# A change to a kernel

A Trainium2 kernel in Tile. Each change is traced through the code before it is run; then its result is given, and at the end why.

## The reference

~~~python
import math
import jax, jax.numpy as jnp
from jax import lax
import numpy as np
D_MODEL = 2048
BATCH = 1
SEQ = 1024
DEPTH = 1
ATT_HEADS = 8
ATT_QK_DIM = 64
ATT_V_DIM = 2 * ATT_QK_DIM
D_ATT = ATT_HEADS * ATT_V_DIM
D_ATT_QK = ATT_HEADS * 2 * ATT_QK_DIM
Q_BLOCK = 128
D_SSM = D_MODEL // 2
SSM_GROUP = 16
SSM_GROUPS = D_SSM // SSM_GROUP
SSM_STATE = 64
DT_MIN = 1e-3
DT_MAX = 1e-1
IN_SIZES = (D_ATT_QK, D_ATT_QK, D_ATT, D_ATT, D_SSM, D_SSM, D_MODEL, D_MODEL)
N_IN = sum(IN_SIZES)
RMS_EPS = 1e-6
kernel_name = "hybrid_diffattn_s5_gated_block"
def rms_norm(x, gain):
    xf = x.astype(jnp.float32)
    y = xf * lax.rsqrt(jnp.mean(xf * xf, axis=-1, keepdims=True) + RMS_EPS)
    return (y * gain.astype(jnp.float32)).astype(x.dtype)
def lambda_init_fn(layer_idx):
    return 0.8 - 0.6 * math.exp(-0.3 * layer_idx)
def diff_attention(q, k, v, lam):
    bsz, seq = q.shape[0], q.shape[1]
    n_blocks = seq // Q_BLOCK
    scale = ATT_QK_DIM ** -0.5
    q_blocks = q.reshape(bsz, n_blocks, Q_BLOCK, ATT_HEADS, 2, ATT_QK_DIM).swapaxes(0, 1)
    k_pos = jnp.arange(seq)
    def one_block(args):
        q_blk, blk = args
        s = jnp.einsum('bqhcd,bkhcd->bhcqk', q_blk, k).astype(jnp.float32) * scale
        q_pos = blk * Q_BLOCK + jnp.arange(Q_BLOCK)
        causal = k_pos[None, :] <= q_pos[:, None]
        s = jnp.where(causal, s, -jnp.inf)
        p = jax.nn.softmax(s, axis=-1)
        w = p[:, :, 0] - lam * p[:, :, 1]
        return jnp.einsum('bhqk,bkhe->bqhe', w.astype(v.dtype), v)
    out = lax.map(one_block, (q_blocks, jnp.arange(n_blocks)))
    return out.swapaxes(0, 1).reshape(bsz, seq, ATT_HEADS, ATT_V_DIM)
def s5_branch(u, lam_re, lam_im, log_dt, b_re, b_im, c_re, c_im, d_skip, w_glu, b_glu):
    f32 = jnp.float32
    bsz, seq, _ = u.shape
    uf = u.astype(f32).reshape(bsz, seq, SSM_GROUPS, SSM_GROUP)
    dt = jnp.exp(log_dt.astype(f32))[:, None]
    lr = lam_re.astype(f32)
    li = lam_im.astype(f32)
    mag = jnp.exp(lr * dt)
    ab_re = mag * jnp.cos(li * dt)
    ab_im = mag * jnp.sin(li * dt)
    nr = ab_re - 1.0
    ni = ab_im
    den = lr * lr + li * li
    coef_re = (nr * lr + ni * li) / den
    coef_im = (ni * lr - nr * li) / den
    br = b_re.astype(f32)
    bi = b_im.astype(f32)
    bb_re = coef_re[..., None] * br - coef_im[..., None] * bi
    bb_im = coef_re[..., None] * bi + coef_im[..., None] * br
    bu_re = jnp.einsum('bsgc,gpc->bsgp', uf, bb_re)
    bu_im = jnp.einsum('bsgc,gpc->bsgp', uf, bb_im)
    a_re = jnp.broadcast_to(ab_re[None, None], (1, seq, SSM_GROUPS, SSM_STATE))
    a_im = jnp.broadcast_to(ab_im[None, None], (1, seq, SSM_GROUPS, SSM_STATE))
    def combine(e1, e2):
        a1r, a1i, b1r, b1i = e1
        a2r, a2i, b2r, b2i = e2
        return (a2r * a1r - a2i * a1i,
                a2r * a1i + a2i * a1r,
                a2r * b1r - a2i * b1i + b2r,
                a2r * b1i + a2i * b1r + b2i)
    _, _, xs_re, xs_im = lax.associative_scan(combine, (a_re, a_im, bu_re, bu_im), axis=1)
    y = (jnp.einsum('bsgp,gcp->bsgc', xs_re, c_re.astype(f32))
         - jnp.einsum('bsgp,gcp->bsgc', xs_im, c_im.astype(f32)))
    y = y.reshape(bsz, seq, D_SSM) + d_skip.astype(f32) * u.astype(f32)
    y = jax.nn.gelu(y.astype(u.dtype))
    return y * jax.nn.sigmoid(y @ w_glu + b_glu)
def setup_inputs(seed: int = 0) -> dict:
    key = jax.random.key(seed)
    ks = jax.random.split(key, 24)
    f32 = jnp.float32
    L = DEPTH
    def nrm(k, shape, std):
        return jax.random.normal(k, shape, f32) * std
    n_idx = jnp.arange(SSM_STATE, dtype=f32)
    lam_re = -0.5 + nrm(ks[10], (L, SSM_GROUPS, SSM_STATE), 0.01)
    lam_im = math.pi * n_idx[None, None, :] + nrm(ks[11], (L, SSM_GROUPS, SSM_STATE), 0.01)
    log_dt = jax.random.uniform(ks[12], (L, SSM_GROUPS), f32,
                                minval=math.log(DT_MIN), maxval=math.log(DT_MAX))
    return {
        "x": jax.random.normal(ks[0], (BATCH, SEQ, D_MODEL), f32),
        "ln_gain": 1.0 + nrm(ks[1], (L, D_MODEL), 0.02),
        "w_in": nrm(ks[2], (L, D_MODEL, N_IN), D_MODEL ** -0.5),
        "q_norm_gain": 1.0 + nrm(ks[3], (L, ATT_QK_DIM), 0.02),
        "k_norm_gain": 1.0 + nrm(ks[4], (L, ATT_QK_DIM), 0.02),
        "lambda_q1": nrm(ks[5], (L, ATT_QK_DIM), 0.1),
        "lambda_k1": nrm(ks[6], (L, ATT_QK_DIM), 0.1),
        "lambda_q2": nrm(ks[7], (L, ATT_QK_DIM), 0.1),
        "lambda_k2": nrm(ks[8], (L, ATT_QK_DIM), 0.1),
        "subln_gain": 1.0 + nrm(ks[9], (L, ATT_V_DIM), 0.02),
        "ssm_lambda_re": lam_re,
        "ssm_lambda_im": lam_im,
        "ssm_log_dt": log_dt,
        "ssm_b_re": nrm(ks[13], (L, SSM_GROUPS, SSM_STATE, SSM_GROUP), (2.0 * SSM_GROUP) ** -0.5),
        "ssm_b_im": nrm(ks[14], (L, SSM_GROUPS, SSM_STATE, SSM_GROUP), (2.0 * SSM_GROUP) ** -0.5),
        "ssm_c_re": nrm(ks[15], (L, SSM_GROUPS, SSM_GROUP, SSM_STATE), (2.0 * SSM_STATE) ** -0.5),
        "ssm_c_im": nrm(ks[16], (L, SSM_GROUPS, SSM_GROUP, SSM_STATE), (2.0 * SSM_STATE) ** -0.5),
        "ssm_d": 1.0 + nrm(ks[17], (L, D_SSM), 0.1),
        "w_glu": nrm(ks[18], (L, D_SSM, D_SSM), D_SSM ** -0.5),
        "b_glu": nrm(ks[19], (L, D_SSM), 0.01),
        "w_proj_att": nrm(ks[20], (L, D_ATT, D_MODEL), D_ATT ** -0.5),
        "w_proj_ssm": nrm(ks[21], (L, D_SSM, D_MODEL), D_SSM ** -0.5),
        "w_out": nrm(ks[22], (L, D_MODEL, D_MODEL), D_MODEL ** -0.5),
    }
def reference(x, ln_gain, w_in, q_norm_gain, k_norm_gain, lambda_q1, lambda_k1, lambda_q2,
              lambda_k2, subln_gain, ssm_lambda_re, ssm_lambda_im, ssm_log_dt, ssm_b_re,
              ssm_b_im, ssm_c_re, ssm_c_im, ssm_d, w_glu, b_glu, w_proj_att, w_proj_ssm, w_out):
    bsz, seq, _ = x.shape
    splits = [int(s) for s in np.cumsum(IN_SIZES)[:-1]]
    for l in range(DEPTH):
        lam_init = lambda_init_fn(l)
        h = rms_norm(x, ln_gain[l])
        proj = h @ w_in[l]
        q, k, v, z_att, u, z_ssm, g_att, g_ssm = jnp.split(proj, splits, axis=-1)
        q = rms_norm(q.reshape(bsz, seq, ATT_HEADS, 2, ATT_QK_DIM), q_norm_gain[l])
        k = rms_norm(k.reshape(bsz, seq, ATT_HEADS, 2, ATT_QK_DIM), k_norm_gain[l])
        v = v.reshape(bsz, seq, ATT_HEADS, ATT_V_DIM)
        lam = (jnp.exp(jnp.sum(lambda_q1[l].astype(jnp.float32) * lambda_k1[l].astype(jnp.float32)))
               - jnp.exp(jnp.sum(lambda_q2[l].astype(jnp.float32) * lambda_k2[l].astype(jnp.float32)))
               + lam_init)
        attn = diff_attention(q, k, v, lam)
        attn = rms_norm(attn, subln_gain[l]) * (1.0 - lam_init)
        y_att = attn.reshape(bsz, seq, D_ATT) * jax.nn.silu(z_att)
        y_ssm = s5_branch(u, ssm_lambda_re[l], ssm_lambda_im[l], ssm_log_dt[l], ssm_b_re[l],
                          ssm_b_im[l], ssm_c_re[l], ssm_c_im[l], ssm_d[l], w_glu[l], b_glu[l])
        y_ssm = y_ssm.astype(x.dtype) * jax.nn.silu(z_ssm)
        merged = (jax.nn.sigmoid(g_att) * (y_att @ w_proj_att[l])
                  + jax.nn.sigmoid(g_ssm) * (y_ssm @ w_proj_ssm[l]))
        x = x + merged @ w_out[l]
    return x
_drawn_inputs = setup_inputs
def setup_inputs(seed=0):
    import zlib
    import numpy as np
    out = dict(_drawn_inputs(seed))
    spreads = {}
    factors = {'ln_gain': 4.846,
     'q_norm_gain': 8.0,
     'k_norm_gain': 8.0,
     'lambda_q1': 200.0,
     'lambda_q2': 3.864,
     'lambda_k2': 5.941,
     'subln_gain': 38.651,
     'ssm_lambda_re': 64.0,
     'ssm_lambda_im': 61.696,
     'ssm_log_dt': 62.12,
     'ssm_b_re': 64.0,
     'ssm_b_im': 64.0,
     'ssm_c_re': 64.0,
     'ssm_c_im': 64.0,
     'ssm_d': 4.386,
     'b_glu': 186.821}
    for name, (base, spread) in spreads.items():
        noise = np.random.default_rng([zlib.crc32(name.encode()), seed]).standard_normal(out[name].shape)
        drawn = base * np.exp(spread * noise) if base else spread * noise
        out[name] = __import__('jax').numpy.asarray(drawn.astype(out[name].dtype))
    for name, factor in factors.items():
        out[name] = (out[name] * factor).astype(out[name].dtype)
    return out
~~~

## The kernel

This version passes the check below. Parts that the changes do not touch are left out, as marked.

~~~python
import itertools
import math
from contextlib import ExitStack
import concourse.bass as bass
import concourse.tile as tile
from concourse import mybir
from concourse._compat import with_exitstack
from concourse.masks import make_identity
F32 = mybir.dt.float32
F32R = mybir.dt.float32r
I32 = mybir.dt.int32
AF = mybir.ActivationFunctionType
ALU = mybir.AluOpType
AX = mybir.AxisListType
PSUM = bass.MemoryType.PSUM
DRAM = bass.MemoryType.DRAM
P = 128
S = 1024
DM = 2048
H = 8
KT = DM // P
NT = S // P
G = 64
CH = 16
NST = 64
TC = 8
NPAIR = G // 2
NP = 1
WT = 512
TAIL = 3
FILL = (11, 10, 10, 10, 11, 10, 10, 10)
KINDS = (("q", 0, 4), ("k", 4, 8), ("v", 8, 12), ("za", 12, 16), ("u", 16, 20), ("zs", 20, 24),
         ("ga", 24, 32), ("gs", 32, 40))
ORDER = (4, 0, 5, 1, 6, 2, 7, 3)
LAG_T = 3.1
LAG_V = 4.5
LAG_S = 0.6
EPS = 1e-6
PACE = 27
WARM = 56
LAM_INIT = 0.8 - 0.6 * math.exp(-0.3 * 0)
NEG = -1.0e30
C_LNG = 0
C_GQ = C_LNG + KT
C_GK = C_GQ + 1
C_SUB = C_GK + 1
C_BGLU = C_SUB + 1
C_LRE = C_BGLU + 8
C_LIM = C_LRE + NPAIR
C_LDT = C_LIM + NPAIR
C_D = C_LDT + NPAIR
N_SMALL = C_D + NPAIR
@with_exitstack
def hybrid_block(ctx: ExitStack, tc: tile.TileContext, x_t, x_n, w_t, w_v, w_glu, w_pa, w_ps,
                 w_out, small, lams, ssm_bc, out):
    nc = tc.nc
    V, A, Q, T, D = nc.vector, nc.scalar, nc.gpsimd, nc.tensor, nc.sync
    def after(ins, other):
        tc.add_manual_dep(ins.ins, other.ins.name,
                          mybir.DependencyInfo(mybir.DependencyClass.Sync, mybir.DependencyReason.DATA),
                          reason="order of loads")
    const = ctx.enter_context(tc.tile_pool(name="const", bufs=1))
    dram = ctx.enter_context(tc.tile_pool(name="dram", bufs=1, space=DRAM))
# ... lines 64 to 66 left out
    def split(hi, lo, src, eng=None):
        A.activation(hi, src, AF.Copy)
        (eng or V).tensor_tensor(lo, src, hi.bitcast(F32), ALU.subtract)
    def load_w(src, n, eng=None, pool=None):
        pool, bufs = (wps[0], 2) if pool is None else (pool, 4)
        raw = pool.tile([P, n, WT // n], F32, name="w_raw", tag="w_raw", bufs=bufs)
        D.dma_start(raw, src)
        hi = pool.tile([P, n, WT // n], F32R, name="w_hi", tag="w_hi")
        lo = pool.tile([P, n, WT // n], F32R, name="w_lo", tag="w_lo")
        split(hi, lo, raw, eng)
# ... lines 77 to 167 left out
    sel = const.tile([P, 160], F32R, name="sel")
# ... lines 169 to 185 left out
    d_yg = dram.tile([8, P, S], F32, name="d_yg")
# ... lines 187 to 196 left out
    V.memset(sel.bitcast(F32), 0.0)
    V.memset(sel[0:64, 32:33].bitcast(F32), 1.0)
    V.memset(sel[64:128, 33:34].bitcast(F32), 1.0)
    with tc.tile_pool(name="mk", bufs=1) as mk:
# ... lines 201 to 209 left out
    def act_half(pool, loader):
        ah = [pool.tile([P, 512], F32R, name="ah", tag=f"ah{k}") for k in range(8)]
        al = [pool.tile([P, 512], F32R, name="al", tag=f"al{k}") for k in range(8)]
        for k in range(8):
            loader(k, ah[k], al[k])
        return ah, al
    def run(steps):
        for _ in steps:
            pass
    def proj_steps(src, a, ps, eng=None, pool=None):
        ah, al = a
        for k in range(8):
            if k % 4 == 0:
                wh, wl = load_w(src[:, k:k + 4], 4, eng, pool)
            for n, (w, b) in enumerate(((wh, ah), (wh, al), (wl, ah))):
                yield T.matmul(ps, lhsT=w[:, k % 4], rhs=b[k], start=(k == 0 and n == 0),
# ... lines 226 to 228 left out
    def ps_tile(t, ct, a, psum, blocks):
# ... lines 230 to 232 left out
        D.dma_start(z, d_gs[ct, :, tk])
        ah, al = a
        for k in range(8):
            if k % 4 == 0:
                wh, wl = blocks()
            for n, (w, b) in enumerate(((wh, ah), (wh, al), (wl, ah))):
                T.matmul(ps, lhsT=w[:, k % 4], rhs=b[k], start=(k == 0 and n == 0), stop=(k == 7 and n == 2))
                if k < 7 or n < 2:
                    yield 0
        with tc.high_priority():
            V.tensor_tensor(z, z, ps, ALU.mult)
        D.dma_start(d_ps[ct, :, tk], z)
        yield 1
    def branch_weights():
        def blocks():
            for n in range(2 * KT):
                for b in range(2):
                    yield load_w(w_ps[n % KT, :, 4 * b:4 * b + 4], 4, Q if n < 2 * KT - TAIL else V)
        it = blocks()
        queue = [next(it)]
        def take():
            queue.append(next(it, None))
            return queue.pop(0)
        return take
    def finished(src, t):
        def ld(k, hi, lo):
            for d_, s_ in zip((hi, lo), src):
                D.dma_start(d_.bitcast(F32), s_[k, :, t * 512:(t + 1) * 512])
        return ld
    A11, S2, S1, S3, A12, A22, S4 = range(7)
    act = ctx.enter_context(tc.tile_pool(name="act", bufs=1, side="right"))
    with ExitStack() as pa_ctx:
        wp_ctx = ExitStack()
        wp = wp_ctx.enter_context(tc.tile_pool(name="wp", bufs=1, side="right"))
        post = wp_ctx.enter_context(tc.tile_pool(name="post", bufs=1, side="right"))
        hp_ctx = ExitStack()
        hpool = hp_ctx.enter_context(tc.tile_pool(name="hpool", bufs=1))
        acc = pa_ctx.enter_context(tc.tile_pool(name="acc", bufs=4, space=PSUM))
        sps_ctx = ExitStack()
        sps = sps_ctx.enter_context(tc.tile_pool(name="sps", bufs=1, space=PSUM))
        def pair_steps(src, w):
            blocks = []
            for i in range(4):
                raw = wp.tile([P, 512], F32, name="w_raw", tag="w_raw", bufs=5)
                D.dma_start(raw, src[:, i])
                blocks.append(raw)
            b12, b11, b22, b21 = blocks
            def value(x, y):
                t = wp.tile([P, 512], F32, name="value", tag="value", bufs=2)
                V.tensor_tensor(t, x, y, ALU.add)
                return t
            def parts(i, t):
                hi = wp.tile([P, 512], F32R, name="w_hi", tag=f"w_hi{i}")
                lo = wp.tile([P, 512], F32R, name="w_lo", tag=f"w_lo{i}")
                split(hi, lo, t)
                w[i] = (hi, lo)
            parts(A11, b11)
            yield
            t1 = value(b12, b11)
            t2 = value(t1, b22)
            parts(S2, t2)
            yield
            parts(A12, b21)
            yield
            parts(S1, t1)
            yield
            parts(S3, value(b12, b22))
# ... lines 300 to 305 left out
        def load_pair(src):
            w = {}
            run(pair_steps(src, w))
# ... lines 309 to 313 left out
        def set_steps(rows, a, steps):
            hs, ls = a
            one, two = slice(0, 512), slice(512, 1024)
            def parts(i, j, x, g=None):
# ... lines 318 to 320 left out
                if g is None:
                    split(hi, lo, x)
# ... lines 323 to 351 left out
        def build_set(rows, steps):
            a = new_set()
            run(set_steps(rows, a, steps))
# ... lines 355 to 367 left out
        def plain_pair(n, steps):
            src = w_s(n, 0)
            def weights(i):
                raw = wp.tile([P, 512], F32, name="w_raw", tag="w_raw", bufs=5)
                D.dma_start(raw, src[:, i])
                hi, lo = (wp.tile([P, 512], F32R, name=x, tag=f"{x}{3 + i}") for x in ("w_hi", "w_lo"))
                split(hi, lo, raw)
                return hi, lo
            at = {(0, 1): 0, (0, 0): 1, (1, 1): 2, (1, 0): 3}
            out = {(0, 0): 0, (0, 1): 1, (1, 1): 2, (1, 0): 3}
            w = {}
            ps = {o: acc.tile([P, 512], F32, name="acc", tag="acc") for o in ((0, 0), (1, 0), (0, 1), (1, 1))}
            for k, t in ((0, 0), (0, 1), (1, 0), (1, 1)):
                if t == 0:
                    w[k, 0] = weights(at[k, 0])
                blocks = next(steps)
                for c in range(2):
                    if t == 0 and c == 1:
                        w[k, 1] = weights(at[k, 1])
                    for j in range(4):
                        hi, lo = blocks[k, t, j]
                        wh, wl = (x[:, j * P:(j + 1) * P] for x in w[k, c])
                        for m, (x, y) in enumerate(((wh, hi), (wh, lo), (wl, hi))):
                            T.matmul(ps[c, t], lhsT=x, rhs=y, start=(k == 0 and j == 0 and m == 0),
                                     stop=(k == 1 and j == 3 and m == 2), skip_group_check=True)
                    if k == 1:
                        st = post.tile([P, 512], F32, name="ps", tag="p1", bufs=2)
                        A.activation(st, ps[c, t], AF.Copy)
# ... lines 396 to 402 stand in the diff
                c = slice(j * P, (j + 1) * P)
# ... lines 404 to 410 stand in the diff
        def pair(w, a, out11, out21, out22, out12):
            def bank():
                return acc.tile([P, 512], F32, name="acc", tag="acc")
            pa = bank()
            products(pa, A11, a, w, True)
            p1 = post.tile([P, 512], F32, name="p1", tag="p1", bufs=2)
            A.activation(p1, pa, AF.Copy)
            pb = bank()
            products(pb, S2, a, w, True)
            u2 = post.tile([P, 512], F32, name="u2", tag="u2", bufs=2)
            A.activation(u2, pb, AF.Copy)
            finish()
            products(pa, A12, a, w, False)
            out11(pa)
            pc = bank()
# ... lines 426 to 432 stand in the diff
                products(pb, A22, a, w, False)
                out21(pb, p1)
                products(pc, S4, a, w, False)
                out12(pc, u2)
            pending.append(rest)
        def part(n, a, k, w=None):
            def copied(ps):
                st = post.tile([P, 512], F32, name="ps", tag="u3")
                A.activation(st, ps, AF.Copy)
                D.dma_start(d_p[n, 0], st)
            def done(i, op):
                def f(ps, u):
                    V.tensor_tensor(u, ps, u, op)
                    D.dma_start(d_p[n, i], u)
                return f
            pair(w or load_pair(w_s(n, k)), a, copied, done(1, ALU.add), done(2, ALU.subtract),
                 done(3, ALU.subtract))
        def whole(n, a, k, done, qp, rbc=None, w=None):
            at = ((0, 0), (0, 1), (1, 1), (1, 0))
            qs = {}
            if rbc is None:
                for i in range(4):
                    qs[i] = qp.tile([P, 512], F32, name="q", tag="q")
                    D.dma_start(qs[i], d_p[n, i])
            def other(i):
                if i not in qs:
                    c = i // 2
                    q = qp.tile([P, S], F32, name="q", tag="xr", bufs=8)
# ... lines 461 to 483 left out
        rb_ctx = ExitStack()
        rbc = rb_ctx.enter_context(tc.tile_pool(name="rbp", bufs=1, side="right")).tile([P, S], F32, name="rbc")
        xp = rb_ctx.enter_context(tc.tile_pool(name="xp", bufs=1, side="right"))
        def row(pool=xp):
            return pool.tile([P, S], F32, name="xr", tag="xr", bufs=8)
        warm = sps.tile([P, P], F32, name="warm", tag="v")
        for i in range(WARM):
            T.matmul(warm, lhsT=idr, rhs=idr, start=True, stop=True)
        blocks = []
        steps = plain_blocks([row() for _ in range(8)], gain)
        def keep():
            for b in steps:
                blocks.append(b)
# ... lines 497 to 501 left out
        for t in range(NT):
            for i in range(2):
                xn = row()
# ... lines 505 to 511 left out
        T.transpose(rt, rstd, ident)
# ... lines 513 to 516 left out
        def normed(k):
            x = row()
# ... lines 519 to 529 left out
        run(steps)
# ... lines 531 to 542 left out
        rb_ctx.close()
        ssm_ctx = ExitStack()
        par = ssm_ctx.enter_context(tc.tile_pool(name="par", bufs=1, side="right"))
# ... lines 546 to 553 left out
        def params():
            with tc.tile_pool(name="pro2", bufs=1, side="right") as pro:
# ... lines 556 to 637 left out
        sp = ssm_ctx.enter_context(tc.tile_pool(name="sp", bufs=1, side="right"))
        ssm = {}
        def ssm_step(i):
            ct, q = divmod(i, 4)
            if q == 0:
                ut = sp.tile([P, S], F32, name="ut", tag="b2")
                D.dma_start(ut, d_u[ct])
                unat = sp.tile([P, 8, TC, CH], F32, name="unat", tag="b1")
                utv = ut.rearrange("p (c j) -> p j c", j=TC)
                for b in range(2):
                    tp = sps.tile([P, 4, P], F32, name="tp", tag="tr", bufs=2)
                    for j in range(4):
                        T.transpose(tp[:, j], utv[:, TC - 1 - (4 * b + j)], ident)
# ... lines 651 to 655 left out
            ssm_unit(ct, q, ssm["unat"], ynat)
# ... lines 657 to 659 left out
            for b in range(2):
                tp = sps.tile([P, 4, P], F32, name="tp", tag="tr", bufs=2)
                for j in range(4):
                    T.transpose(tp[:, j], ynat[:, 4 * b + j].rearrange("p g c -> p (g c)"), ident)
                A.activation(yt[:, :, 4 * b:4 * b + 4].rearrange("p c j -> p j c"), tp, AF.Copy)
            D.dma_start(d_yg[ct], yt.rearrange("p c j -> p (c j)"))
        def ssm_unit(ct, q, unat, ynat):
            p0 = ct * 4 + q
            pr = slice(p0, p0 + NP)
            tp = sps.tile([P, 2, P], F32, name="tp", tag="tr", bufs=2)
            for g in range(2):
                T.transpose(tp[:, g], unat[:, 2 * q + g].rearrange("p j c -> p (j c)"), ident)
# ... lines 672 to 703 left out
            for r in range(NP):
                for i in range(2):
                    T.transpose(tp[:, r, :, i], bp[:, i, r].rearrange("p j c -> p (j c)"), ident)
# ... lines 707 to 709 left out
            for r in range(NP):
                for i in range(2):
                    T.matmul(gp[:, r], lhsT=bd[:, r, i], rhs=ca[:, i, r, 0:TC].rearrange("p t c -> p (t c)"),
# ... lines 713 to 725 left out
            for g in range(2):
                T.matmul(vp[:, g // 2, g % 2], lhsT=bm[:, g], rhs=u[:, g], start=True, stop=True)
# ... lines 728 to 766 left out
            for r in range(NP):
                for g2 in range(2):
                    g = 2 * r + g2
                    T.matmul(yp[:, r, g2 * P:(g2 + 1) * P], lhsT=sst[:, g], rhs=cm[:, g],
                             start=True, stop=False, skip_group_check=True)
                    T.matmul(yp[:, r, g2 * P:(g2 + 1) * P], lhsT=u[:, g], rhs=kr[:, g],
                             start=False, stop=True, skip_group_check=True)
            ypf = yp.rearrange("p r n -> p (r n)")
            w1 = sp.tile([P, 256], F32, name="w1", tag="ro", bufs=2)
            A.activation(w1, ypf, AF.Square)
            V.tensor_scalar(w1, w1, 0.044715, 1.0, ALU.mult, ALU.add)
            V.tensor_tensor(w1, w1, ypf, ALU.mult)
            A.activation(w1, w1, AF.Sigmoid, scale=2.0 * math.sqrt(2.0 / math.pi))
            V.tensor_tensor(ynat[:, :, 2 * q:2 * q + 2, :].rearrange("p j g c -> p g j c"),
                            w1.rearrange("p (g j c) -> p g j c", g=2, c=CH),
                            yp.rearrange("p r (g j c) -> p (r g) j c", g=2, c=CH), ALU.mult)
        order = [(kind, n) for kind, i, j in KINDS for n in range(i, j) if kind != "u"]
        units = 0
        for i, (_, n) in enumerate(order):
            part(n, a, 1)
            while units < min(NPAIR, (i + 1) * NPAIR / PACE):
                ssm_step(units)
                units += 1
                if units == NPAIR:
                    ssm_ctx.close()
                    xp_ctx = ExitStack()
                    xp = xp_ctx.enter_context(tc.tile_pool(name="xp2", bufs=1, side="right"))
                    rows = [row(xp) for _ in range(8)]
                    for k in range(8):
                        D.dma_start(rows[k], d_x[k])
                    prepare(rows)
        finish()
        w = {}
        a = build_set(rows, pair_steps(w_s(order[0][1], 0), w))
# ... lines 801 to 807 stand in the diff
        n_norms = [0, 0]
# ... lines 809 to 815 stand in the diff
                yield
                tp = sps.tile([P, 4, 32], F32, name="rqp", tag="tr", bufs=2)
                for j in range(4):
                    T.transpose(tp[:, j], y[:, j * P:(j + 1) * P], ident[0:32, 0:32])
                V.tensor_copy(rq[:, :, 4 * t:4 * t + 4].rearrange("p a t -> p t a"), tp[:, :, 0:16])
            V.tensor_scalar(nrq, rq, -1.0, None, ALU.mult)
# ... lines 822 to 833 stand in the diff
        def split_tiles():
            return (stg.tile([P, 512], F32R, name="sh_", tag="sh_"),
                    stg.tile([P, 512], F32R, name="sl_", tag="sl_", bufs=1))
        def evac_q(h, t, st):
            tk = slice(t * 512, (t + 1) * 512)
            hi, lo = split_tiles()
            A.activation(hi, st, AF.Copy, scale=gqk)
            V.scalar_tensor_tensor(lo, st, gqk, hi.bitcast(F32), ALU.mult, ALU.subtract)
            store2([d[h, :, tk] for d in d_qs], hi, lo)
            norms(st, 2 * h, t)
        def evac_k(h, t, st):
            D.dma_start(d_k[h, :, t * 512:(t + 1) * 512], st)
            norms(st, 16 + 2 * h, t)
        def norms_k():
            def load(n):
                h, t = divmod(n, 2)
                st = stg.tile([P, 512], F32, name="ks", tag="ks", bufs=1)
                D.dma_start(st, d_k[h, :, t * 512:(t + 1) * 512])
                rb = stg.tile([P, 512], F32, name="rb", tag="rb", bufs=1)
                for c in range(2):
                    D.dma_start(rb[64 * c:64 * c + 64],
                                d_rk[2 * h + c:2 * h + c + 1, t * 512:(t + 1) * 512].to_broadcast([64, 512]))
                return st, rb
            ahead = load(0)
            for n in range(16):
                yield
                h, t = divmod(n, 2)
                st, rb = ahead
                V.tensor_tensor(st, st, rb, ALU.mult)
                hi, lo = split_tiles()
                split(hi, lo, st)
                store2([d[h, :, t * 512:(t + 1) * 512] for d in d_ks], hi, lo)
                if n < 15:
                    ahead = load(n + 1)
        def evac_v(h, t, st):
            tp = sps.tile([P, 512], F32, name="vt", tag="tr", bufs=2)
            for j in range(4):
                T.transpose(tp[:, j * P:(j + 1) * P], st[:, j * P:(j + 1) * P], ident)
            hi, lo = split_tiles()
            split(hi, lo, tp)
            store2([d[h, :, t * 512:(t + 1) * 512] for d in d_vs], hi, lo)
        def evac_gate(dst, silu, src=None):
            def f(i, t, st):
                if silu:
                    sg = stg.tile([P, 512], F32, name="sg", tag="sq")
                    A.activation(sg, st, AF.Sigmoid)
                    if src is not None:
                        y = stg.tile([P, 512], F32, name="y", tag="ks", bufs=1)
                        D.dma_start(y, src[i, :, t * 512:(t + 1) * 512])
                        V.tensor_tensor(st, st, y, ALU.mult)
                    Q.tensor_tensor(st, st, sg, ALU.mult)
                else:
                    A.activation(st, st, AF.Sigmoid)
                D.dma_start(dst[i, :, t * 512:(t + 1) * 512], st)
            return f
        evacs = {"q": evac_q, "k": evac_k, "v": evac_v, "za": evac_gate(d_za, True), "zs": evac_gate(d_zs, True, d_yg),
                 "ga": evac_gate(d_ga, False), "gs": evac_gate(d_gs, False)}
        first = {kind: i for kind, i, _ in KINDS}
        for i, (kind, n) in enumerate(order):
# ... lines 893 to 905 stand in the diff
        hp_ctx.close()
        sps_ctx.close()
        wp_ctx.close()
        marks = {}
        def head_steps(h):
            n = itertools.count()
            def load(dst, src):
                ins = D.dma_start(dst.bitcast(F32), src)
                i = next(n)
                if h:
                    after(ins, marks[(h - 1) * NT + 1 + i // 2])
            qs, kh, kl, vs = tiles = [], [], [], []
            for c in range(2):
                rows = slice(64 * c, 64 * c + 64)
                q_, k1, k2 = (kq.tile([P, S], F32R, name=n, tag=f"{n}{c}") for n in ("qs", "kh", "kl"))
                for e in range(2):
                    for x, d_ in ((q_, d_qs[e]), (k1, d_ks[0]), (k2, d_ks[1])):
                        load(x[64 * e:64 * e + 64], d_[h, rows])
                        yield tiles
                qs.append(q_)
                kh.append(k1)
                kl.append(k2)
            for n_, d_ in zip(("vh", "vl"), d_vs):
                vs.append(kq.tile([P, NT, P], F32R, name=n_, tag=n_))
                load(vs[-1], d_[h].rearrange("p (t c) -> p t c", c=P))
                yield tiles
        def load_head(h):
            return list(head_steps(h))[-1]
        wps.append(ctx.enter_context(tc.tile_pool(name="wpool", bufs=3)))
        ev = ctx.enter_context(tc.tile_pool(name="ev", bufs=2))
        kq_ctx = ctx.enter_context(ExitStack())
        kq = kq_ctx.enter_context(tc.tile_pool(name="kq", bufs=2))
        gl_ctx = ExitStack()
        gl = gl_ctx.enter_context(tc.tile_pool(name="gl", bufs=2))
        gw = gl_ctx.enter_context(tc.tile_pool(name="gw", bufs=1, side="right"))
        heads = {}
        def first_head():
            for heads[0] in head_steps(0):
                yield
        head0 = first_head()
        def yg_inputs(t):
            def ld(k, hi, lo):
                r = gl.tile([P, 512], F32, name="ya", tag="ya", bufs=4)
                D.dma_start(r, d_yg[k, :, t * 512:(t + 1) * 512])
                split(hi, lo, r)
            return ld
        def gate_weights(ct):
            ws = []
            for b in range(2):
                raw = gw.tile([P, 4, P], F32, name="w_raw", tag="w_raw", bufs=3)
                D.dma_start(raw, w_glu[ct, :, 4 * b:4 * b + 4])
                hi, lo = (gw.tile([P, 4, P], F32R, name=n, tag=n, bufs=4) for n in ("w_hi", "w_lo"))
                split(hi, lo, raw)
                ws.append((hi, lo))
            return ws
        ahead = gate_weights(0)
        ya = [act_half(act, yg_inputs(0)), act_half(gw, yg_inputs(1))]
        for ct in range(8):
            ws, ahead = ahead, gate_weights(ct + 1) if ct < 7 else None
            for t in range(2):
                tk = slice(t * 512, (t + 1) * 512)
                if 2 * ct + t > 1:
                    next(head0, None)
                r = gl.tile([P, 512], F32, name="r", tag="r", bufs=3)
                D.dma_start(r, d_zs[ct, :, tk])
                ps = acc.tile([P, 512], F32, name="pg", tag="acc")
                for k in range(8):
                    wh, wl = (x[:, k % 4] for x in ws[k // 4])
                    for n, (x, y) in enumerate(((wh, ya[t][0][k]), (wh, ya[t][1][k]), (wl, ya[t][0][k]))):
                        T.matmul(ps, lhsT=x, rhs=y, start=(k == 0 and n == 0), stop=(k == 7 and n == 2))
                sg = gl.tile([P, 512], F32, name="sg", tag="sg")
                A.activation(sg, ps, AF.Sigmoid, bias=sm[:, C_BGLU + ct:C_BGLU + ct + 1])
                V.tensor_tensor(r, r, sg, ALU.mult)
                hi, lo = (gl.tile([P, 512], F32R, name=n, tag=n) for n in ("yh", "yl"))
                split(hi, lo, r)
                for d_, s_ in zip(d_ys, (hi, lo)):
                    D.dma_start(d_[ct, :, tk], s_.bitcast(F32))
            if ct == 6:
                ps_weights = branch_weights()
        run(head0)
        gl_ctx.close()
    ac2 = ctx.enter_context(tc.tile_pool(name="ac2", bufs=1, space=PSUM, side="right"))
    sums = const.tile([P, H, NT, 2], F32, name="sums")
    ssq = const.tile([P, H, NT], F32, name="ssq")
    with ExitStack() as at:
        at.enter_context(kq_ctx.pop_all())
        wtp = at.enter_context(tc.tile_pool(name="wtp", bufs=1))
        pex = at.enter_context(tc.tile_pool(name="pex", bufs=2))
        osp = at.enter_context(tc.tile_pool(name="osp", bufs=2))
        tiny = at.enter_context(tc.tile_pool(name="tiny", bufs=6))
        ssp = at.enter_context(tc.tile_pool(name="ssp", bufs=2, space=PSUM))
        tps = at.enter_context(tc.tile_pool(name="tps", bufs=1, space=PSUM))
        def weights(i, h, tt, ld):
            qs, kh, kl, _ = ld
# ... lines 1000 to 1008 left out
            for c in range(2):
                for b in range(0, w, 512):
                    n = min(512, w - b)
                    for m, kk in enumerate((kh[c], kl[c])):
                        T.matmul(sc[c][:, b:b + n], lhsT=qs[c][:, tt * P:(tt + 1) * P],
                                 rhs=kk[:, b:b + n], start=(m == 0), stop=(m == 1 and b + n < w),
                                 skip_group_check=True)
                T.matmul(sc[c][:, w - P:w], lhsT=idr, rhs=maskr, start=False, stop=True,
                         skip_group_check=True)
# ... lines 1018 to 1029 left out
        def transpose_w(tt, w, wt):
            t = tt % 4
            for j0 in range(0, tt + 1, 4):
                n = min(4, tt + 1 - j0)
                tp = tps.tile([P, 4, P], F32, name="tp", tag="tp", bufs=2)
                for j in range(n):
                    T.transpose(tp[:, j], w[:, (j0 + j) * P:(j0 + j + 1) * P], ident)
                split(wt[0][:, j0:j0 + n, t * P:(t + 1) * P], wt[1][:, j0:j0 + n, t * P:(t + 1) * P],
                      tp[:, 0:n])
        def values(h, qb, wt, ld):
            nk = 4 * qb + 4
            vh, vl = ld[3]
            wth, wtl = wt
            op = tps.tile([P, 512], F32, name="op", tag="op")
            for j in range(nk):
                q0 = max(0, j - 4 * qb) * P
                for m, (v_, w_) in enumerate(((vh, wth), (vh, wtl), (vl, wth))):
                    T.matmul(op[:, q0:], lhsT=v_[:, j], rhs=w_[:, j, q0:],
                             start=(j == 0 and m == 0), stop=(j == nk - 1 and m == 2),
                             skip_group_check=True)
# ... lines 1050 to 1059 left out
        def sums_of(h, qb, sq):
            sm_ = tps.tile([P, 4, 2], F32, name="osm", tag="op")
            for t in range(4):
                T.matmul(sm_[:, t], lhsT=sq[:, t * P:(t + 1) * P], rhs=ones2, start=True, stop=True)
            V.tensor_copy(ssq[:, h, 4 * qb:4 * qb + 4], sm_[:, :, 0])
        late = []
        def put(i, f):
            late.append((i, f))
            late.sort(key=lambda a: a[0])
        def drain(i):
            while late and late[0][0] <= i:
                late.pop(0)[1]()
        at_step, turn, own = [0.0], [0], [False]
        def filler_bank():
            turn[0] ^= 1
            if ended:
                return bank(ssp, "s")() if turn[0] else bank(ac2)()
            own[0] = bool(turn[0]) and (at_step[0] < NT - 2 or not 0.2 < at_step[0] % NT < 4.3)
            return bank(tps, "op")() if own[0] else bank(ac2)()
        def filler():
            psa0 = act_half(act, finished(d_ys, 0))
            for ct in range(KT):
                yield from ps_tile(0, ct, psa0, filler_bank, ps_weights)
            psa.append(act_half(act, finished(d_ys, 1)))
            for ct in range(KT - TAIL):
                yield from ps_tile(1, ct, psa[0], filler_bank, ps_weights)
# ... lines 1086 to 1088 left out
        def feed(n):
            owed[0] += n
            while owed[0] > 0:
# ... lines 1092 to 1099 left out
        def give_bank():
            while own[0]:
                owed[0] -= 1
                step()
        with tc.manual_schedule(engines={T.engine}):
            for h in range(H):
                ld = heads.get(h) or load_head(h)
                wts = [[wtp.tile([P, 4 * qb + 4, 512], F32R, name=n, tag=f"{n}{qb}") for n in ("wth", "wtl")]
                       for qb in range(2)]
                for n, tt in enumerate(ORDER):
                    i = h * NT + n
                    qb = tt // 4
                    w = weights(i, h, tt, ld)
                    q = FILL[n]
                    put(i + LAG_T, lambda a=(tt, w, wts[qb]): transpose_w(*a))
                    if tt % 4 == 3:
                        def vals(i=i, h=h, qb=qb, wt=wts[qb], ld=ld):
                            give_bank()
                            sq = values(h, qb, wt, ld)
# ... lines 1119 to 1128 left out
            ended.append(1)
            while late:
                feed(6)
                late.pop(0)[1]()
# ... lines 1133 to 1142 left out
        T.transpose(fp, fr.rearrange("p h t -> p (h t)"), ident)
# ... lines 1144 to 1146 left out
    prp = ctx.enter_context(tc.tile_pool(name="prp", bufs=2))
    mg = ctx.enter_context(tc.tile_pool(name="mg", bufs=1))
    po = ctx.enter_context(tc.tile_pool(name="po", bufs=5, space=PSUM))
    ac3 = ctx.enter_context(tc.tile_pool(name="ac3", bufs=2, space=PSUM))
    wp2 = ctx.enter_context(tc.tile_pool(name="wp2", bufs=4))
    def pa_inputs(t, pool):
        tk = slice(t * 512, (t + 1) * 512)
        late = []
        def ld(k, hi, lo):
            r = prp.tile([P, 512], F32, name="pr", tag="pr", bufs=4)
            D.dma_start(r, d_o[k, :, tk])
            f = prp.tile([P, 512], F32, name="pf", tag="pf", bufs=3)
            D.dma_start(f, d_f[k:k + 1, tk].to_broadcast([P, 512]))
            V.tensor_tensor(r, r, f, ALU.mult)
            late.append((hi, lo, r))
            if k:
                split(*late[k - 1])
            if k == 7:
                split(*late[k])
        return act_half(pool, ld)
    halves = [pa_inputs(0, mg)]
    for ct in range(KT - TAIL, KT):
        run(ps_tile(1, ct, psa[0], bank(ac2), ps_weights))
    halves.append(pa_inputs(1, act))
    for t in range(2):
        tk = slice(t * 512, (t + 1) * 512)
        mh, ml = [], []
        for ct in range(KT):
            ps = ac3.tile([P, 512], F32, name="pc", tag="pc")
            mark = list(proj_steps(w_pa[ct], halves[t], ps, None, wp2))[0]
            z = ev.tile([P, 512], F32, name="z", tag="z")
            D.dma_start(z, d_ga[ct, :, tk])
            r = prp.tile([P, 512], F32, name="r", tag="r")
            D.dma_start(r, d_ps[ct, :, tk])
            V.tensor_tensor(z, z, ps, ALU.mult)
            V.tensor_tensor(r, r, z, ALU.add)
            mh.append(mg.tile([P, 512], F32R, name="mh", tag=f"mh{ct}"))
            ml.append(mg.tile([P, 512], F32R, name="ml", tag=f"ml{ct}"))
            split(mh[ct], ml[ct], r)
        for cb in range(4):
            ps = [po.tile([P, 512], F32, name="o", tag="o") for _ in range(4)]
            for k in range(KT):
                wh, wl = load_w(w_out[cb, :, k:k + 1], 1, None, wp2)
                for i in range(4):
                    tt = slice(i * P, (i + 1) * P)
                    for n, (a, w) in enumerate(((mh, wh), (mh, wl), (ml, wh))):
                        T.matmul(ps[i], lhsT=a[k][:, tt], rhs=w[:, 0],
# ... lines 1194 to 1200 left out
def layout(np, inputs):
# ... lines 1202 to 1207 left out
    d["x_t"] = x.T.reshape(KT, P, S).transpose(1, 0, 2)
# ... lines 1209 to 1221 left out
    d["w_glu"] = tiles(f["w_glu"][0])
# ... lines 1223 to 1225 left out
    def pairs(a):
# ... lines 1227 to 1230 left out
    dd = f["ssm_d"][0].reshape(NPAIR, 32).T
    dd = np.concatenate([dd, dd, dd, dd], axis=0)
    d["small"] = np.concatenate([
        f["ln_gain"][0].reshape(KT, P).T, rep(f["q_norm_gain"][0][:, None]),
        rep(f["k_norm_gain"][0][:, None]), f["subln_gain"][0][:, None],
        f["b_glu"][0].reshape(8, P).T, pairs(f["ssm_lambda_re"][0]), pairs(f["ssm_lambda_im"][0]),
        pairs(ldt), dd], axis=1)
    d["lams"] = np.stack([f["lambda_q1"][0], f["lambda_q2"][0], f["lambda_k1"][0], f["lambda_k2"][0]])[None]
    d["ssm_bc"] = np.stack([
        pairs(f["ssm_b_re"][0]), pairs(f["ssm_b_im"][0]),
        pairs(f["ssm_c_re"][0].transpose(0, 2, 1)), pairs(f["ssm_c_im"][0].transpose(0, 2, 1))], axis=2)
    return d
_INS = ["x_t", "x_n", "w_t", "w_v", "w_glu", "w_pa", "w_ps", "w_out", "small", "lams", "ssm_bc"]
def kernel(**inputs):
# ... lines 1245 to 1250 left out
    for name in _INS:
        a = _np.ascontiguousarray(laid[name])
        arrays[f"in_{name}_dram"] = a
        args.append(nc.dram_tensor(f"in_{name}_dram", a.shape, mybir.dt.from_np(a.dtype), kind="ExternalInput").ap())
    args.append(nc.dram_tensor("out_0_dram", (S, DM), F32, kind="ExternalOutput").ap())
# ... lines 1256 to 1259 left out
~~~

## The check

Each version is built for the chip and then run in the instruction-level simulator with its race detector on. The run must end, and the outputs must be finite and agree with the reference within bounds. A version can fail by a data race, a semaphore race, a deadlock, NaN or inf, wrong values, a read of memory that it has not written, or a refusal by the build. The simulator fills memory that was never written with NaN and refuses most reads of bytes that still belong to an earlier tile. Tile gives a tile its slot at its first write; tiles of one tag take their slots in the order in which the code first writes them, while other ready work may be reordered; a deadlock over slots is found when the kernel is built.

## Change 1, to the kernel above

~~~diff
--- before.py
+++ after.py
@@ -396,7 +396,11 @@
                         D.dma_start(d_p[n, out[c, t]], st)
         def gain(k):
             return sm[:, C_LNG + k:C_LNG + k + 1]
+        tick, postponed = [0], []
         def products(ps, i, a, w, start):
+            tick[0] += 1
+            while postponed and postponed[0][0] <= tick[0]:
+                postponed.pop(0)[1]()
             hs, ls = a
             wh, wl = w[i]
             for j in range(4):
@@ -404,7 +408,7 @@
                 for n, (x, y) in enumerate(((wh, hs), (wh, ls), (wl, hs))):
                     T.matmul(ps, lhsT=x[:, c], rhs=y[i][j], start=(start and j == 0 and n == 0),
                              stop=(j == 3 and n == 2), skip_group_check=True)
-        pending = []
+        pending, turn, more = [], [0], []
         def finish():
             if pending:
                 pending.pop()()
@@ -426,7 +430,11 @@
             products(pc, S1, a, w, True)
             V.tensor_tensor(pc, pc, p1, ALU.subtract)
             products(pb, S3, a, w, False)
-            u3 = post.tile([P, 512], F32, name="u3", tag="u3")
+            turn[0] ^= 1
+            if more and turn[0]:
+                u3 = more[0].tile([P, 512], F32, name="u3", tag="u3", bufs=1)
+            else:
+                u3 = post.tile([P, 512], F32, name="u3", tag="u3")
             A.activation(u3, pb, AF.Copy)
             out22(pc, u3)
             def rest():
@@ -801,7 +809,8 @@
         xp_ctx.close()
         ev_ctx = ExitStack()
         stg = ev_ctx.enter_context(tc.tile_pool(name="stg", bufs=2, side="right"))
-        qp = ev_ctx.enter_context(tc.tile_pool(name="qp", bufs=8, side="right"))
+        more.append(stg)
+        qp = ev_ctx.enter_context(tc.tile_pool(name="qp", bufs=5, side="right"))
         rq = const.tile([P, 16, NT], F32, name="rq")
         nrq = const.tile([P, 16, NT], F32, name="nrq")
         nps = [sps.tile([P, 512], F32, name=f"nps{t}", tag=("v", "y")[t]) for t in range(2)]
@@ -809,7 +818,7 @@
         def qk_norms():
             for t in range(2):
                 v = stg.tile([32, 512], F32, name="nv", tag="sq")
-                y = stg.tile([32, 512], F32, name="ny", tag="ny", bufs=1)
+                y = stg.tile([32, 512], F32, name="ny", tag="rb", bufs=1)
                 V.tensor_scalar(v, nps[t][0:32], 1.0 / 64, EPS, ALU.mult, ALU.add)
                 newton_rsqrt(stg, y, v, "nr")
                 D.dma_start(d_rk[:, t * 512:(t + 1) * 512], y[16:32])
@@ -822,12 +831,14 @@
         def norms(src, row, t):
             sq = stg.tile([P, 512], F32, name="sq", tag="sq")
             A.activation(sq, src, AF.Square)
-            hi, lo = split_tiles()
+            hi, lo = (stg.tile([P, 512], F32R, name=n, tag=n) for n in ("nh", "nl"))
             split(hi, lo, sq)
-            for n, m in enumerate((hi, lo)):
-                T.matmul(nps[t], lhsT=sel[:, 32 - row:160 - row], rhs=m,
-                         start=(n_norms[t] == 0), stop=(n_norms[t] == 31), skip_group_check=True)
-                n_norms[t] += 1
+            def add():
+                for m in (hi, lo):
+                    T.matmul(nps[t], lhsT=sel[:, 32 - row:160 - row], rhs=m,
+                             start=(n_norms[t] == 0), stop=(n_norms[t] == 31), skip_group_check=True)
+                    n_norms[t] += 1
+            postponed.append((tick[0] + 3, add))
         def store2(dst, hi, lo):
             for d_, s_ in zip(dst, (hi, lo)):
                 D.dma_start(d_, s_.bitcast(F32))
@@ -893,13 +904,13 @@
             f, m = evacs[kind], n - first[kind]
             whole(n, a, 0, lambda c, t, st, f=f, m=m: f(2 * m + c, t, st), qp, None, w)
             w = None
-            if n == 8:
+            if n == 9:
                 steps = qk_norms()
-            if n in (8, 10, 12):
+            if n in (9, 11, 13):
                 next(steps, None)
-            if i == 12:
+            if i == 20:
                 ks = norms_k()
-            if i >= 12:
+            if i >= 20:
                 next(ks, None)
         finish()
         ev_ctx.close()
~~~

### Trace

**1. Inventory.**
- Hunk 1: `tick`, `postponed` are added, and `products` pops due closures before its own matmuls.
- Hunk 2: adds `turn`, `more`.
- Hunk 3: `u3` alternates between `post` tag `u3` and, once `more` is filled, `stg` tag `u3`, bufs=1.
- Hunk 4: `more.append(stg)`; `qp` goes from 8 to 5 bufs.
- Hunk 5: `ny` moves from tag `ny` to tag `rb`, bufs=1.
- Hunk 6: `norms` writes its halves into new tags `nh`, `nl` (2 bufs each) and postpones the `nps[t]` matmuls by three ticks.
- Hunk 7: `qk_norms` is started at n=9 and advanced at 9, 11, 13; `norms_k` is made at i=20 and advanced for i>=20.

**2. Ticks.** One pair calls `products` seven times: A11 (+1), S2 (+2), the previous pair's A22 (+3) and S4 (+4) inside `finish()`, A12 (+5), S1 (+6), S3 (+7). The outputs, and so the `norms` calls, fall at ticks 3 and 4 (previous pair), then 5 and 7. They are due at 6, 7, 8 and 10. The list stays sorted because the due tick only grows. Earlier pairs raise `tick` with `postponed` empty, which is harmless.

**3. Are all 32 matmuls issued per bank before `nps` is read?** Sixteen `norms` calls per t (8 heads of q, 8 of k) give 32 matmuls, so `n_norms` runs 0 to 31. It is counted inside `add`, so `start` and `stop` follow the issue order. The last k outputs come from pair n=7's `rest`, run in pair n=8 at +3 and +4. They are due at +6 and +7, and are popped at S1 and S3 of pair 8. `qk_norms` first runs after `whole(9)`. The accumulation is complete in code order, and both `nps` banks are read only after it.

**4. Slots of `nh`/`nl`.** At tick 5 there are three calls outstanding (ticks 3, 4, 5) against two slots. The third `nh` write needs the matmul that `add` issues at tick 6, which is later in the code. Does that matmul need anything behind the third write? It reads `sel` and the first `hi`, `lo`, already split, and accumulates into `nps[t]`. In code order it stands after A12's products, which need only the weights, the activations and `pa`, and before S1. None of these waits for the third `nh`. At tick 7 the outstanding ones are those of ticks 5 and 7. No cycle; ScalarE merely stalls or other work is placed first.

**5. Closures.** `def add()` captures `hi`, `lo`, `row`, `t` as locals of one `norms` call, so nothing is rebound by a loop. `src` is read at once by the Square, so `u3` and `q` lifetimes are not prolonged by the postponement.

**6. Slots of `q`.** `whole` loads four `q` tiles while the previous pair's out21 and out12 are pending, so six can be wanted against five. New q3 (the last load) may wait for the previous out21 or out12. Those run in this pair's `finish()`, after A11 and S2, which read no `q`. q3 is first needed in a `rest` one pair later. Other loads that are ready can be placed before it. This closes without a cycle.

**7. `u3`.** `turn` alternates, and each tag holds one tile. `out22(pc, u3)` is its printed consumer and is called at once; `rest` uses `p1` and `u2`. `ev_ctx.close()` comes after the last `finish()`, and no later `pair` call is printed. `products` names `postponed` in the same scope, and nothing is left in it after pair 8.

**8. Tag `rb`.** `ny` for t=0 is written in the step at n=9 and last read by the transposes at n=11. The t=1 `ny` is written at n=11 and read at n=13. `norms_k` first takes `rb` at i=20, after both. The `d_rk` rows are stored at n=9 and n=11, before any `norms_k` load. Order holds.

**9. Space.** `nh` and `nl` add 8 KiB per partition, `u3` 2 KiB; `ny` frees 2 KiB and `qp` frees 6 KiB. Growth is about 2 KiB, and the total cannot be formed from the printed lines.

**10. Length of the loop.** `order` leaves out `u`: q 4, k 4, v 4, za 4, zs 4, ga 8, gs 8, which is 36 entries, i=0..35. Before the change, `if i >= 12` gave 24 calls of `next(ks, None)`. Now `if i >= 20` gives i=20..35, which is 16 calls. How many does the generator need?

**11. Running `norms_k` by hand.** Its loop is `for n in range(16): yield` with the work after the yield.
- Call 1 (i=20): `ahead = load(0)`, stops at the yield of n=0. No store.
- Call 2 (i=21): finishes n=0, stores `d_ks` for h=0, t=0, loads 1, yields at n=1.
- Call 9 (i=28): finishes n=7, loads 8, yields at n=8.
- Call 16 (i=35): finishes n=14 (h=7, t=0), loads 15, yields at n=15.

A call 17 is needed for n=15, that is h=7, t=1. The old 24 calls covered it; the new 16 do not. The question is whether anything else drains it.

**12. After the loop.** The hunk shows `finish()` and `ev_ctx.close()` directly after `next(ks, None)`, and the next printed lines are `hp_ctx.close()`, `sps_ctx.close()`, `wp_ctx.close()`. The hunk covers lines 893 to 905 exactly, so nothing is hidden between. There is no `run(ks)`. `evac_k` writes `d_k`, not `d_ks`; among the printed lines only `store2` in `norms_k` writes `d_ks`. Columns 512..1023 of `d_ks[0][7]` and `d_ks[1][7]` are therefore never written.

**13. Who reads them.** `head_steps(7)` loads `(k1, d_ks[0]), (k2, d_ks[1])` with `d_[h, rows]`, all 1024 columns. The scores of head 7 use `kk[:, b:b + n]`, and for tt=4 and above these reach the unwritten columns. `ORDER` starts with 4, so the first score tile of head 7 already consumes them. The unwritten DRAM holds NaN, so the read itself is the first event and NaN would follow from it.

**14. Weighing.** The postponed matmuls, the five `q` slots and the `rb` reuse all close. The missing seventeenth advance of `norms_k` is certain on every schedule. The forecast is a read of DRAM never written, when head 7's keys are loaded; NaN in the scores is its consequence and the nearest alternative label.

Verdict before the run: it reads memory that it has not written, or goes out of bounds (chance of passing: 3 in 100).

### Result

The version produced NaN or inf.

~~~text
NonfiniteError: d_k0_75 has 32768 nan elements, 50%
~~~

## Trying a fix

Steps 11 to 13 found it. The name `d_k0_75` likely denotes `d_ks[0][7]`; one `load` reads 64 × 1024 = 65536 elements, and its unwritten columns 512..1023 give 32768, the stated 50%. The repair must supply the seventeenth advance. Starting at i=19 would overlap pending `zs` uses of tag `ks`.

~~~diff
--- before.py
+++ after.py
@@ -914,4 +914,5 @@
                 next(ks, None)
         finish()
+        run(ks)
         ev_ctx.close()
         hp_ctx.close()
~~~

`run(ks)` resumes n=15, stores both halves of head 7, t=1, and ends without another load. `stg` is still open, and no new tile tag or space is added. The stores precede head 7's loads in the code, so their dependence is tracked. All 16 blocks are now written. A small risk remains that the early stop hid a numerical fault or a race in the later attention phase. Chance of passing: 91 in 100.

The patched version passed the check.

The pass confirms that the missing seventeenth advance was the fault and that no second one lay behind it in this check; the patched version was not run on a chip. `run(ks)` cures it: head 7's last block is now computed and stored. The patch keeps every line of the change and gives up only the placing of that block inside the loop, so it follows the last `finish()`. The text before the run took the name for `d_ks[0][7]`. The code indexes one tile by head, so the name would stand for `d_ks[0]`, and it is the count that fits one load of head 7. That `d_k0_75` is `d_ks[0]` rests on a left-out line. The remark on i=19 follows from the code; no run tested it.

## Why change 1 failed

A generator runs only as far as its last advance. With the work after each `yield`, sixteen blocks need seventeen advances or a drain. The rule comes from the code. Before the change, i=12..35 gave 24 calls, and these protected the lines.

A chip would be harmed (not run). The code leaves head 7's late keys as whatever DRAM held, so the scores of its query tiles 4 to 7 use stale bytes. The NaN fill comes from the simulator's stated behaviour.

The trace in hindsight. The forecast had the right cause, but it named the first event as a read of unwritten memory, where the message reports NaN. Steps 10 to 12 decided it, and the patched version bears them out.

Step 13 says "the read itself is the first event and NaN would follow from it". The place holds, since the reported count fits one load of head 7's keys. The order does not: the check reported the fill met there as NaN, so NaN was the reported event and not a later one. Step 14 repeats this with "NaN in the scores is its consequence", but the report names `d_k0_75` and no score tile.

The other counts hold on recount: due ticks 6, 7, 8 and 10, 32 matmuls per bank, and about 2 KiB of growth. Step 9 left the space total open. The failing version reached the simulator, so its space fitted. Step 6 rested partly on the loads being reordered; the patched version keeps the five `q` slots and passes.

To carry over. When a change alters how often a generator is advanced, for example by moving the loop index at which this starts, count the remaining advances against its yields plus one for work after the last yield, and look for a final drain before its output is read.
